# A change to a kernel

A Trainium2 kernel in raw Bass. Each change is traced through the code before it is run; then its result is given, and at the end why.

## The inputs

From the reference program:

~~~python
D_MODEL = 1024
BATCH = 1
SEQ = 256
DEPTH = 2
GRID_W = 64
CTX_LEN = 256
HEAD_DIM = 64
BRANCH_WIDTH = D_MODEL // 2
N_BRANCH = 4
DIFF_HEADS = BRANCH_WIDTH // (2 * HEAD_DIM)
NA_HEADS = BRANCH_WIDTH // HEAD_DIM
NA_KH = 8
NA_KW = 16
GQA_Q_HEADS = BRANCH_WIDTH // HEAD_DIM
GQA_KV_HEADS = 2
SWA_Q_HEADS = BRANCH_WIDTH // HEAD_DIM
SWA_KV_HEADS = 2
SWA_WINDOW = 128
Q_BLOCK = 128
D_FF = ((8 * D_MODEL // 3 + 255) // 256) * 256
FFN_RES_WEIGHT = 0.5
ROPE_THETA = 10000.0
NORM_EPS = 1e-6
N_MOD = 9
kernel_name = "hybrid_gated_branch_dit_block"
_drawn_inputs = setup_inputs
def setup_inputs(seed: int = 0) -> dict:
    key = jax.random.key(seed)
    ks = jax.random.split(key, 20)
    _, in_width = _segments()
    f32 = jnp.float32
    def w(k, shape, fan_in, mult=1.0):
        return jax.random.normal(k, shape, f32) * (mult * fan_in ** -0.5)
    def gain(k, shape):
        return 1.0 + 0.05 * jax.random.normal(k, shape, f32)
    return {
        "x": jax.random.normal(ks[0], (BATCH, SEQ, D_MODEL), f32),
        "c": jax.random.normal(ks[1], (BATCH, D_MODEL), f32),
        "ctx": jax.random.normal(ks[2], (BATCH, CTX_LEN, D_MODEL), f32),
        "c_ctx": jax.random.normal(ks[3], (D_MODEL,), f32),
        "w_mod": w(ks[4], (DEPTH, D_MODEL, N_MOD * D_MODEL), D_MODEL, 0.5),
        "b_mod": 0.02 * jax.random.normal(ks[5], (DEPTH, N_MOD * D_MODEL), f32),
        "norm_gain": gain(ks[6], (DEPTH, 6, D_MODEL)),
        "ffn_w_gate": w(ks[7], (DEPTH, 2, D_MODEL, D_FF), D_MODEL),
        "ffn_w_up": w(ks[8], (DEPTH, 2, D_MODEL, D_FF), D_MODEL),
        "ffn_w_down": w(ks[9], (DEPTH, 2, D_FF, D_MODEL), D_FF),
        "w_in": w(ks[10], (DEPTH, D_MODEL, in_width), D_MODEL),
        "w_branch": w(ks[11], (DEPTH, N_BRANCH, BRANCH_WIDTH, D_MODEL), BRANCH_WIDTH),
        "w_out": w(ks[12], (DEPTH, D_MODEL, D_MODEL), D_MODEL),
        "diff_lambda": 0.1 * jax.random.normal(ks[13], (DEPTH, 4, HEAD_DIM), f32),
        "diff_subln": gain(ks[14], (DEPTH, 2 * HEAD_DIM)),
        "na_bias": 0.1 * jax.random.normal(ks[15], (DEPTH, NA_HEADS, 2 * NA_KH - 1, 2 * NA_KW - 1), f32),
        "qk_norm": gain(ks[16], (DEPTH, 2, HEAD_DIM)),
        "sink": 0.5 * jax.random.normal(ks[17], (DEPTH, SWA_Q_HEADS), f32),
    }
def setup_inputs(seed=0):
    import zlib
    import numpy as np
    out = dict(_drawn_inputs(seed))
    spreads = {}
    factors = {'diff_lambda': 4.549,
     'diff_subln': 2.866,
     'na_bias': 32.311,
     'qk_norm': 8.0,
     'sink': 63.607}
    for name, (base, spread) in spreads.items():
        noise = np.random.default_rng([zlib.crc32(name.encode()), seed]).standard_normal(out[name].shape)
        drawn = base * np.exp(spread * noise) if base else spread * noise
        out[name] = jnp.asarray(drawn.astype(out[name].dtype))
    for name, factor in factors.items():
        out[name] = (out[name] * factor).astype(out[name].dtype)
    return out
~~~

## The kernel

This version passes the check below. Parts that the changes do not touch are left out, as marked.

~~~python
import math
from contextlib import ExitStack
import numpy as np
import concourse.bass as bass
from concourse import mybir
F32 = mybir.dt.float32
F32R = mybir.dt.float32r
ALU = mybir.AluOpType
ACT = mybir.ActivationFunctionType
AX = mybir.AxisListType
P = 128
D = 1024
DEPTH = 2
S_X = 256
S_C = 256
S_ALL = S_X + S_C
GRID_W = 64
HD = 64
KT = D // P
BW = D // 2
BT = BW // P
# ... lines 22 to 28 left out
SCALE = HD ** -0.5
MASKED = -1e30
UNIT = 8 * P
SLOTS = 4
AHEAD = 2
DOWN_K = (6, 5, 6, 5)
# ... lines 35 to 40 stand in the diff
for _name, _w in (("c", KT * 2), ("b_mod", DEPTH * MODT * 2), ("gain", DEPTH * 6 * KT), ("lam", DEPTH * 4 * HD),
                  ("subln", DEPTH), ("qk_gain", DEPTH * 2), ("sink", DEPTH * 8), ("cos", S_X), ("sin", S_X),
                  ("ident", P), ("pairs", P), ("mask", 2 * 2 * P)):
# ... lines 44 to 52 left out
    at, starts = 0, {}
# ... lines 54 to 68 left out
        self.sem, self.base = sem, base
    def at(self, k):
        return self.base + k
# ... lines 72 to 74 left out
    def new(self, name, total):
        if name not in self.sems:
            self.sems[name] = self.ctx.enter_context(self.nc.semaphore(name))
            self.counts[name] = 0
        s = Signal(self.sems[name], self.counts[name])
        self.counts[name] += total
        return s
def past(k):
    return not isinstance(k, int) or k > 0
# ... lines 84 to 90 left out
def build(nc, tokens, small, weights, w_mod, na_rows, h_kept, out, stop=None):
    STARTS, N_UNITS = unit_starts()
    with ExitStack() as ctx:
# ... lines 94 to 96 left out
        def place(name, shape, dt, at):
            return nc.alloc_sbuf_tensor_at(name, [P] + shape, dt, offset=start + at)
        KB = 1024
        at = 0
# ... lines 101 to 104 left out
        u_high = place("u_high", [KT, S_ALL], F32R, at)
        u_low = place("u_low", [KT, S_ALL], F32R, at + 16 * KB)
# ... lines 107 to 115 left out
        sq = place("sq", [2, S_ALL], F32, at); at += 4 * KB
        rstd = place("rstd", [2, S_ALL], F32, at)
        ssq = place("ssq", [S_ALL], F32, at + 2 * KB)
        na_bias = place("na_bias", [2, 2, S_X], F32, at); at += 4 * KB
        tmp = place("tmp", [2, S_ALL], F32, at); at += 4 * KB
        ones = place("ones", [P], F32, at); at += 512
        stat = place("stat", [2, 6, 2], F32, at); at += 96
        lam = place("lam", [DEPTH, 8], F32, at); at += DEPTH * 32
        eps = place("eps", [2], F32, at); at += 32
# ... lines 125 to 127 left out
        proj = place("proj", [12, S_ALL], F32, big - 16 * KB)
        at_mix = big + 8 * KB
        q_high = place("q_high", [BT, S_ALL], F32R, at_mix)
        q_low = place("q_low", [BT, S_ALL], F32R, at_mix + 8 * KB)
        k_high = place("k_high", [BT, S_ALL], F32R, at_mix + 16 * KB)
        k_low = place("k_low", [BT, S_ALL], F32R, at_mix + 24 * KB)
        v_high = place("v_high", [4, BW], F32R, at_mix + 32 * KB)
# ... lines 135 to 140 stand in the diff
        gate = place("gate", [KT, S_ALL], F32, at_mix + 64 * KB)
        acc = place("acc", [KT, S_ALL], F32, acc_at)
        silu_g = place("silu_g", [2, S_ALL], F32, acc_at)
# ... lines 144 to 146 left out
        ps = ctx.enter_context(nc.psum_tensor("ps", [P, 8, 512], F32))
        def sm(name, layer=0, n=1):
            a, w = SMALL[name]
            w //= n
            return smalls[:, a + layer * w:a + (layer + 1) * w]
# ... lines 152 to 155 left out
        pairs = sm("pairs")
        gain_of = [smv("gain", l, DEPTH, "p (a k) -> p a k", a=6) for l in range(DEPTH)]
        b_mod = smv("b_mod", pattern="p (t s) -> p t s", s=2)
        signals = Signals(nc, ctx)
# ... lines 160 to 166 left out
        bias_landed = [signals.new(f"bias_landed{i}", 0) for i in range(2)]
        h_saved = signals.new("h_saved", 0)
        h_back = signals.new("h_back", 0)
        def fetch(sp, n, width, j):
            if not isinstance(n, int) or n >= SLOTS:
                sp.wait_ge(used.sem, n - SLOTS + 1)
            src = weights[n, :, 0:width] if isinstance(n, int) else weights[bass.ds(n, 1), :, 0:width].rearrange("a p w -> (a p) w")
            sp.dma_start(raw[j][:, 0:width // P].rearrange("p a b -> p (a b)"), src).then_inc(landed[j].sem, 16)
        def split_high(act, n, n0, width=8):
            s = n0 % SLOTS
            act.wait_ge(landed[s].sem, (n0 // SLOTS + 1) * 16 + (n - n0) * (16 // SLOTS))
            act.activation(w_high[:, s, 0:width], raw[s][:, 0:width], ACT.Copy).then_inc(high_made.sem, 1)
        def split_low(dve, n, n0, width=8):
            dve.wait_ge(high_made.sem, n + 1)
# ... lines 181 to 187 stand in the diff
                for a, (w, x) in enumerate(terms):
                    if before:
# ... lines 190 to 200 stand in the diff
        mod_landed = [signals.new(f"mod_landed{i}", 0) for i in range(2)]
        mod_used = signals.new("mod_used", 0)
        mod_added = signals.new("mod_added", 0)
# ... lines 204 to 211 left out
        def mod_unit(pe, q, q0, w, c, half, behind):
            if c == 0 and (not isinstance(q, int) or q >= 2 * behind):
                pe.wait_ge(mod_added.sem, q - behind)
            for k in range(KT):
                done = pe.matmul(ps[:, 4 + half, 2 * c:2 * c + 2], w[:, k], silu_c[:, k], start=k == 0, stop=k == KT - 1)
# ... lines 217 to 225 left out
        stages = []
# ... lines 227 to 266 left out
        class Norm(Stage):
# ... lines 268 to 277 left out
            def scalar(self, act):
                T = self.T
                for k in range(KT):
                    if self.h_ready:
                        act.wait_ge(self.h_ready.sem, self.h_ready.at(k + 1))
                    if past(k - 1):
                        act.wait_ge(self.summed.sem, self.summed.at(k - 1))
                    act.activation(sq[:, k % 2, 0:T], h[:, k, 0:T], ACT.Square).then_inc(self.squared.sem, 1)
                make_rstd(act, self.summed, KT, self.rstd_steps, ps[:, 7, 0:T], rstd[:, 0, 0:T], 1.0 / D)
                for k in range(KT):
                    act.wait_ge(self.scaled.sem, self.scaled.at(k + 1))
                    for s, a, b in segments(T):
                        i = act.activation(u_high[:, k, a:b], tmp[:, k % 2, a:b], ACT.Identity,
# ... lines 291 to 296 stand in the diff
                        pe.wait_ge(ones_set.sem, ones_set.at(1))
                    pe.matmul(ps[:, 7, 0:self.T], ones[:, :], sq[:, k % 2, 0:self.T], start=k == 0, stop=k == KT - 1)\
                        .then_inc(self.summed.sem, 1)
            def vector(self, dve):
# ... lines 301 to 307 left out
                def scale(k):
# ... lines 309 to 324 left out
        def make_rstd(act, source, count, steps, total, into, scale, step=0):
            act.wait_ge(source.sem, source.at(count))
            act.activation(into, total, ACT.Ln, scale=scale, bias=eps[:, 0:1]).then_inc(steps.sem, 1)
            act.wait_ge(steps.sem, steps.at(step + 1))
            act.activation(into, into, ACT.Exp, scale=-0.5).then_inc(steps.sem, 1)
# ... lines 330 to 470 left out
        class Residual(Stage):
# ... lines 472 to 483 left out
            def vector(self, dve):
# ... lines 485 to 503 left out
                for k in range(KT):
# ... lines 505 to 507 left out
                    dve.tensor_tensor(h[:, k, 0:self.T], h[:, k, 0:self.T], tmp[:, k % 2, 0:self.T], ALU.add).then_inc(self.h_ready.sem, 1)
        class Branch(Stage):
            def __init__(self, layer, index, T, norm, before):
                self.l, self.index, self.b, self.T, self.norm, self.before = layer, index, BRANCHES[index], T, norm, before
                b = self.b
                self.nk = N_K[b]
                self.tiles = BT + 2 * self.nk
                self.roped, self.normed = b != "B", b == "C"
# ... lines 516 to 524 stand in the diff
                if follows:
# ... lines 526 to 534 stand in the diff
                else:
                    self.staged, self.staged_at = before.taken, len(before.window)
                self.taken = signals.new("product_taken", len(self.window))
# ... lines 538 to 556 left out
                self.probs = signals.new("probs_ready", J)
                self.flipped = signals.new("probs_turned", J)
                self.pt_high = signals.new("probs_high_made", J)
# ... lines 560 to 574 stand in the diff
                if b in "BD":
# ... lines 576 to 593 stand in the diff
                def four(i, base):
                    for c in range(4):
                        n = n1 + base + c
                        if past(4 * i + base + c - 1):
                            pe.wait_ge(self.projected.sem, self.projected.at(4 * i + base + c - 1))
                        w = W[base + c]
                        product(pe, n + 4 * i, n, [(ps[:, 6 + c % 2, 0:w], [(k, k) for k in range(KT)])],
                                lambda k: u_high[:, k, 0:w], lambda k: u_low[:, k, 0:w],
# ... lines 602 to 618 stand in the diff
                if c >= 2:
                    pe.wait_ge(self.merged.sem, self.merged.at(2 * c - 2))
# ... lines 621 to 623 left out
            def tensor(self, pe):
                b, T, J = self.b, self.T, self.J
                if not self.before:
                    self.first_projections(pe)
                else:
                    pe.wait_ge(self.before.y_ready.sem, self.before.y_ready.at(self.before.y_count))
                pe.wait_ge(self.staged.sem, self.staged.at(self.staged_at))
                for tt in range(4):
# ... lines 632 to 650 stand in the diff
                    pe.wait_ge(self.before.merged.sem, self.before.merged.at(KT))
                def scores(j):
                    t, q, key, nkeys = self.steps[j]
# ... lines 654 to 656 left out
                    for s in range(2):
                        rows = slice(s * HD, (s + 1) * HD)
# ... lines 659 to 670 left out
                def mix(j):
                    t, q, key, nkeys = self.steps[j]
# ... lines 673 to 679 stand in the diff
                        for a, (c, vv, pp) in enumerate(terms):
                            m = pe.matmul(ps[:, 4 + j % 2, s * P:(s + 1) * P], vv[:, key // P + c, vt * P:(vt + 1) * P],
# ... lines 682 to 721 stand in the diff
                    act.wait_ge(self.head_summed.sem, self.head_summed.at(i - 1))
                act.activation(sq[:, i % 2, 0:W], proj[:, slot, 0:W], ACT.Square).then_inc(self.head_squared.sem, 1)
            def high_of_qk(self, act, i):
                slot, W, hi, lo = self.prep[i]
                if self.roped:
                    act.wait_ge(self.turned.sem, self.turned.at(i + 1))
                act.activation(hi[:, 0:W], proj[:, slot, 0:W], ACT.Copy).then_inc(self.part_high.sem, 1)
            def scalar(self, act):
                b, T, J = self.b, self.T, self.J
                if not self.before:
                    n1 = STARTS[self.l, "Aproj"]
                    W = [T] * BT + [S_ALL] * 2 * self.nk
                    act.wait_ge(h_saved.sem, h_saved.at(16 * (self.l + 1)))
                    def four(i, base):
                        for c in range(4):
# ... lines 737 to 739 left out
                            slot = 4 * i + base + c
# ... lines 741 to 746 left out
                for tt in range(4):
                    act.wait_ge(self.v_turned.sem, self.v_turned.at(tt + 1))
# ... lines 749 to 764 stand in the diff
                    for i in items:
                        self.high_of_qk(act, i)
                def exps(j):
# ... lines 768 to 774 left out
                    for s in range(2):
                        e = act.activation(prob[:, j % 2, s, 0:nkeys], ps[:, s, 0:nkeys], ACT.Exp,
                                           bias=stat[:, j % 2, 1, s:s + 1], scale=SCALE, accum_out=stat[:, j % 2, 2, s:s + 1])
                    e.then_inc(self.expd.sem, 1)
                def high_of_probs(j):
                    nkeys, ns = self.steps[j][3], 1 if b == "A" else 2
                    act.wait_ge(self.flipped.sem, self.flipped.at(j + 1))
                    if past(j):
                        act.wait_ge(self.mixed.sem, self.mixed.at(j))
                    act.activation(pt_high[:, 0:ns, 0:nkeys], ps[:, 2:2 + ns, 0:nkeys], ACT.Copy).then_inc(self.pt_high.sem, 1)
                def high_of_out(j):
# ... lines 786 to 847 stand in the diff
                dve.wait_ge(used.sem, self.n_mix + c + 1)
                for r in range(2):
                    m = 2 * c + r
                    z = ps[:, b0 + r, 0:T]
                    if self.index == 0:
                        dve.scalar_tensor_tensor(out=acc[:, m, 0:T], in0=gate[:, m, 0:T], scalar=1.0, in1=z,
                                                 op0=ALU.add, op1=ALU.mult).then_inc(self.merged.sem, 1)
# ... lines 855 to 861 left out
            def vector(self, dve):
                b, T, J = self.b, self.T, self.J
# ... lines 864 to 869 left out
                dve.wait_ge(self.staged.sem, self.staged.at(self.staged_at))
                for tt in range(4):
# ... lines 872 to 910 stand in the diff
                    dve.wait_ge(self.maxed.sem, self.maxed.at(j + 1))
                    if b == "D":
                        sink = smv("sink", self.l, DEPTH, "p (t s) -> p t s", s=2)[:, t]
                        dve.scalar_tensor_tensor(out=stat[:, j % 2, 5], in0=stat[:, j % 2, 0], scalar=SCALE, in1=sink,
                                                 op0=ALU.mult, op1=ALU.max).then_inc(self.sums.sem, 1)
                        dve.wait_ge(self.sums.sem, self.sums.at(3 * j + 1))
                        dve.tensor_tensor(stat[:, j % 2, 3], sink, stat[:, j % 2, 5], ALU.subtract).then_inc(self.sunk.sem, 1)
                        dve.tensor_scalar(stat[:, j % 2, 1], stat[:, j % 2, 5], -1.0, None, ALU.mult).then_inc(self.shifted.sem, 1)
                    else:
                        dve.tensor_scalar(stat[:, j % 2, 1], stat[:, j % 2, 0], -SCALE, None, ALU.mult).then_inc(self.shifted.sem, 1)
                def scale_probs(j):
                    nkeys = self.steps[j][3]
                    st = stat[:, j % 2]
                    total = st[:, 2]
# ... lines 925 to 937 left out
                    else:
                        dve.reciprocal(st[:, 3], total).then_inc(self.sums.sem, 1 if b == "D" else 3)
                        dve.wait_ge(self.sums.sem, self.sums.at(3 * j + 3))
# ... lines 941 to 943 left out
                def low_of_probs(j):
                    nkeys, ns = self.steps[j][3], 1 if b == "A" else 2
                    dve.wait_ge(self.pt_high.sem, self.pt_high.at(j + 1))
                    dve.tensor_tensor(pt_low[:, 0:ns, 0:nkeys], ps[:, 2:2 + ns, 0:nkeys], pt_high[:, 0:ns, 0:nkeys], ALU.subtract)\
                        .then_inc(self.pt_low.sem, 1)
# ... lines 949 to 988 stand in the diff
            def pool(self, pool):
                if not self.before:
                    pool.wait_ge(self.norm.ready.sem, self.norm.ready.at(KT))
                    pool.dma_start(h_kept, h[:, :, :]).then_inc(h_saved.sem, 16)
                if self.roped:
                    for i, (slot, W, hi, lo) in enumerate(self.prep):
                        x = proj[:, slot, 0:S_X]
                        pool.wait_ge(self.shuffled.sem, self.shuffled.at(i + 1))
                        pool.tensor_tensor(x, x, sm("cos"), ALU.mult).then_inc(self.cosined.sem, 1)
# ... lines 998 to 1057 left out
        h_ready = None
# ... lines 1059 to 1120 left out
        def _(act):
# ... lines 1122 to 1127 left out
        def _(dve):
# ... lines 1129 to 1131 left out
            for st in stages:
                st.vector(dve)
        @block.tensor
# ... lines 1135 to 1140 stand in the diff
    widths = [("a_q", BW), ("a_k", BW), ("a_v", BW), ("b_q", BW), ("b_k", BW), ("b_v", BW),
              ("c_q", BW), ("c_k", P), ("c_v", P), ("d_q", BW), ("d_k", P), ("d_v", P)] + [(f"gate{i}", D) for i in range(4)]
    seg, at = {}, 0
# ... lines 1144 to 1155 left out
    _, total = unit_starts()
    weights = np.zeros((total, P, UNIT), f)
# ... lines 1158 to 1206 left out
    cos, sin = np.cos(ang), np.sin(ang)
    row = np.arange(P) % HD
    part, half, fr = row // 32, row % 32 // 16, row % 16
# ... lines 1210 to 1217 left out
    rows = S_X // GRID_W
# ... lines 1219 to 1227 left out
def kernel(**inputs):
# ... lines 1229 to 1232 left out
    for name, v in lay_out(inputs).items():
        v = np.ascontiguousarray(v, dtype=np.float32)
        arrays[f"in_{name}"] = v
        args.append(nc.dram_tensor(f"in_{name}", v.shape, F32, kind="ExternalInput").ap())
    args.append(nc.dram_tensor("h_kept", (P, KT, S_ALL), F32, kind="Internal").ap())
    args.append(nc.dram_tensor("out_tokens", (P, KT, S_X), F32, kind="ExternalOutput").ap())
# ... lines 1239 to 1242 left out
~~~

## The check

Each version is built for the chip and then run in the instruction-level simulator with its race detector on. The run must end, and the outputs must be finite and agree with the reference within bounds. A version can fail by a data race, a semaphore race, a deadlock, NaN or inf, wrong values, a read of memory that it has not written, or a refusal by the build. The simulator fills memory that was never written with NaN and refuses most reads of bytes that still belong to an earlier tile.

## Change 1, to the kernel above

~~~diff
--- before.py
+++ after.py
@@ -35,6 +35,8 @@
 DOWN_WIDTH = max(DOWN_K) * P
 MOD_FIRST = 2 * KT
 BRANCHES = "ABCD"
+AHEAD_OF = {True: (4, 2, 3, 2), False: (4, 3, 4, 3)}
+BEHIND_OF = (2, 1, 1, 1)
 N_K = {"A": BT, "B": BT, "C": 1, "D": 1}
 SMALL = {}
 _at = 0
@@ -135,6 +137,8 @@
         v_low = place("v_low", [4, BW], F32R, at_mix + 40 * KB)
         a_high = place("a_high", [KT, S_ALL], F32R, at_mix + 16 * KB)
         a_low = place("a_low", [KT, S_ALL], F32R, at_mix + 32 * KB)
+        o_a = place("o_a", [BT, S_ALL], F32, at_mix)
+        head_rstd = place("head_rstd", [4, S_ALL], F32, at_mix + 48 * KB)
         pt_high = place("pt_high", [2, 4 * P], F32R, at_mix + 48 * KB)
         pt_low = place("pt_low", [2, 4 * P], F32R, at_mix + 52 * KB)
         prob = place("prob", [2, 2, S_ALL], F32, at_mix + 56 * KB)
@@ -181,7 +185,7 @@
             s = n0 % SLOTS
             dve.tensor_tensor(w_low[s][:, 0:width], raw[s][:, 0:width],
                               w_high[:, s, 0:width], ALU.subtract).then_inc(low_made.sem, 1)
-        def product(pe, n, n0, outs, x_high, x_low, first=True, last=True, before=None):
+        def product_high(pe, n, n0, outs, x_high, x_low, first=True, before=None):
             s = n0 % SLOTS
             pe.wait_ge(high_made.sem, n + 1)
             for o, terms in outs:
@@ -190,11 +194,16 @@
                         before(x)
                     pe.matmul(o, w_high[:, s, w], x_high(x), start=first and a == 0, stop=False)
                     pe.matmul(o, w_high[:, s, w], x_low(x), start=False, stop=False)
+        def product_low(pe, n, n0, outs, x_high, last=True):
+            s = n0 % SLOTS
             pe.wait_ge(low_made.sem, n + 1)
             for o, terms in outs:
                 for a, (w, x) in enumerate(terms):
                     done = pe.matmul(o, w_low[s][:, w], x_high(x), start=False, stop=last and a == len(terms) - 1)
             done.then_inc(used.sem, 1)
+        def product(pe, n, n0, outs, x_high, x_low, first=True, last=True, before=None):
+            product_high(pe, n, n0, outs, x_high, x_low, first, before)
+            product_low(pe, n, n0, outs, x_high, last)
         def split_next(act_or_dve, f, n, n0, width=8):
             if n0 + AHEAD < N_UNITS:
                 f(act_or_dve, n + AHEAD, n0 + AHEAD, width)
@@ -291,6 +300,9 @@
                                            bias=mod[:, self.shift + k, s:s + 1])
                     i.then_inc(self.high.sem, 1)
             def tensor(self, pe):
+                if self.h_ready:
+                    self.sums(pe)
+            def sums(self, pe):
                 for k in range(KT):
                     pe.wait_ge(self.squared.sem, self.squared.at(k + 1))
                     if self.l == 0 and self.j == 0 and k == 0:
@@ -516,9 +528,11 @@
                 self.prep = [(BT + i, S_ALL, k_high[:, i], k_low[:, i]) for i in range(self.nk)]
                 self.prep += [(i, T, q_high[:, i], q_low[:, i]) for i in range(BT)]
                 n = len(self.prep)
-                self.steps = [(t, q, 0, S_ALL) for t in range(BT) for q in (0, P)]
-                if T > S_X:
-                    self.steps += [(t, q, S_X, S_C) for t in range(BT) for q in (S_X, S_X + P)]
+                self.steps = []
+                for t in range(BT):
+                    self.steps += [(t, q, 0, S_ALL) for q in (0, P)]
+                    if T > S_X:
+                        self.steps += [(t, q, S_X, S_C) for q in (S_X, S_X + P)]
                 J = self.J = len(self.steps)
                 follows = BRANCHES[index + 1] if index + 1 < len(BRANCHES) else None
                 self.window = [("gate", m, T) for m in range(KT)]
@@ -526,9 +540,19 @@
                     self.window += [("proj", t, T if t < BT else S_ALL) for t in range(BT + 2 * N_K[follows])]
                 self.n_window = STARTS[layer, b + "window"]
                 self.n_mix = STARTS[layer, b + "mix"]
-                self.ahead = (2 if T > S_X else 4) if before else 4
-                rest = len(self.window) - self.ahead
-                self.share = [(self.ahead + rest * j // J, self.ahead + rest * (j + 1) // J) for j in range(J)]
+                self.ahead = AHEAD_OF[T > S_X][index]
+                self.behind = BEHIND_OF[index]
+                weights = [2]
+                for _, _, key, _ in self.steps:
+                    weights += [3, 3] if key == 0 else [2, 2]
+                parts = [(w, part) for w in range(self.ahead, len(self.window) - self.behind) for part in ("high", "low")]
+                self.points, total, done, upto = [], sum(weights), 0, 0
+                for weight in weights:
+                    upto += weight
+                    end = len(parts) * upto // total
+                    self.points.append(parts[done:end])
+                    done = end
+                self.points.append([(w, part) for w in range(len(self.window) - self.behind, len(self.window)) for part in ("high", "low")])
                 if not before:
                     self.projected = signals.new("projected", self.tiles)
                     self.staged, self.staged_at = self.projected, self.tiles
@@ -560,15 +584,15 @@
                 self.pt_low = signals.new("probs_low_made", J)
                 self.mixed = signals.new("values_mixed", J)
                 self.o_high = signals.new("branch_high_made", J)
-                self.o_low = signals.new("branch_low_made", J)
+                self.o_low = signals.new("branch_low_made", J if b != "A" else 0)
                 sub = BT if b == "A" else 0
-                self.sub_joined = signals.new("sub_joined", sub)
                 self.sub_squared = signals.new("sub_squared", sub)
                 self.sub_summed = signals.new("sub_summed", sub)
                 self.sub_rstd = signals.new("sub_rstd", 2 * sub)
                 self.sub_scaled = signals.new("sub_scaled", sub)
                 self.sub_high = signals.new("sub_high_made", sub)
                 self.sub_low = signals.new("sub_low_made", sub)
+                self.o_done = self.o_high if b == "A" else self.o_low
                 self.y_ready, self.y_count = (self.sub_low, BT) if b == "A" else (self.o_low, J)
                 self.gated = signals.new("branch_gated", KT if index else 0)
                 self.merged = signals.new("branch_merged", KT)
@@ -576,18 +600,24 @@
                     self.masked = signals.new("scores_biased" if b == "B" else "scores_masked", 8)
             def carriers(self):
                 keys, queries = list(range(self.nk)), list(range(self.nk, len(self.prep)))
-                out = []
+                out, rotated = [], keys + queries
                 if self.before:
                     for c in range(BT):
-                        mine = [i for i in keys if (i + BT - self.nk) == c]
-                        out.append(("mix", c, mine))
-                    keys = []
+                        turn = [i for i in rotated if min(i, BT - 1) == c] if self.b == "D" else []
+                        out.append(("mix", c, turn, [] if self.normed else [i for i in keys if i + BT - self.nk == c]))
+                    if not self.normed:
+                        keys = []
+                    if self.b == "D":
+                        rotated = []
                 items = keys + queries
+                n = self.ahead - (self.b == "C")
                 for g in range(self.ahead):
-                    out.append(("gate", g, items[len(items) * g // self.ahead:len(items) * (g + 1) // self.ahead]))
+                    turn = rotated[4 * g:4 * g + 4]
+                    h = g - (self.b == "C")
+                    out.append(("gate", g, turn, items[len(items) * h // n:len(items) * (h + 1) // n] if h >= 0 else []))
                 return out
             def head_items(self, c):
-                return [i for i in range(len(self.prep)) if self.normed and min(i // 2, BT - 1) == c]
+                return [i for i in range(len(self.prep)) if self.normed and i // 2 == c]
             def first_projections(self, pe):
                 W = [self.T] * BT + [S_ALL] * 2 * self.nk
                 n1 = STARTS[self.l, "Aproj"]
@@ -602,17 +632,23 @@
                                 before=(lambda k: pe.wait_ge(self.norm.ready.sem, self.norm.ready.at(k + 1))) if base + c == 0 else None)
                 four(0, 0)
                 repeat(pe, 2, lambda i: four(i, BT))
-            def window_unit(self, pe, w):
+            def window_part(self, pe, w, part):
                 kind, t, W = self.window[w]
                 n = self.n_window + w
+                outs = [(ps[:, 6 + w % 2, 0:W], [(k, k) for k in range(KT)])]
+                if part == "low":
+                    product_low(pe, n, n, outs, lambda k: u_high[:, k, 0:W])
+                    return
                 if w >= 2:
                     pe.wait_ge(self.taken.sem, self.taken.at(w - 1))
                 elif self.before:
                     pe.wait_ge(self.before.merged.sem, self.before.merged.at(6))
                 else:
                     pe.wait_ge(self.projected.sem, self.projected.at(self.tiles))
-                product(pe, n, n, [(ps[:, 6 + w % 2, 0:W], [(k, k) for k in range(KT)])],
-                        lambda k: u_high[:, k, 0:W], lambda k: u_low[:, k, 0:W])
+                product_high(pe, n, n, outs, lambda k: u_high[:, k, 0:W], lambda k: u_low[:, k, 0:W])
+            def window_parts(self, pe, point):
+                for w, part in self.points[point]:
+                    self.window_part(pe, w, part)
             def mix_unit(self, pe, c):
                 if c == 0:
                     pe.wait_ge(self.taken.sem, self.taken.at(len(self.window)))
@@ -632,19 +668,20 @@
                     for c in range(self.nk):
                         v = pe.transpose(ps[:, tt, c * P:(c + 1) * P], proj[:, BT + self.nk + c, tt * P:(tt + 1) * P], ident)
                     v.then_inc(self.v_turned.sem, 1)
-                for kind, c, _ in self.carriers():
+                for kind, c, _, _ in self.carriers():
                     if kind == "gate":
-                        self.window_unit(pe, c)
+                        self.window_part(pe, c, "high")
+                        self.window_part(pe, c, "low")
                         continue
                     self.before.mix_unit(pe, c)
                     for i in self.head_items(c):
                         pe.wait_ge(self.head_squared.sem, self.head_squared.at(i + 1))
-                        if i < 2:
+                        if i < 4:
                             pe.wait_ge(self.v_low.sem, self.v_low.at(i + 1))
                         else:
-                            pe.wait_ge(self.head_rstd.sem, self.head_rstd.at(2 * (i - 2) + 2))
+                            pe.wait_ge(self.head_rstd.sem, self.head_rstd.at(i - 3))
                         W = self.prep[i][1]
-                        pe.matmul(ps[:, i % 2, 0:W], pairs, sq[:, i % 2, 0:W], start=True, stop=True).then_inc(self.head_summed.sem, 1)
+                        pe.matmul(ps[:, i % 4, 0:W], pairs, sq[:, i % 2, 0:W], start=True, stop=True).then_inc(self.head_summed.sem, 1)
                 pe.wait_ge(self.part_low.sem, self.part_low.at(len(self.prep)))
                 pe.wait_ge(self.v_low.sem, self.v_low.at(4))
                 if self.before:
@@ -673,7 +710,7 @@
                     vt = t if self.nk == BT else 0
                     pe.wait_ge(self.pt_low.sem, self.pt_low.at(j + 1))
                     if past(j - 1):
-                        pe.wait_ge(self.o_low.sem, self.o_low.at(j - 1))
+                        pe.wait_ge(self.o_done.sem, self.o_done.at(j - 1))
                     for s in range(1 if b == "A" else 2):
                         terms = [(c, vv, pp) for c in range(nkeys // P)
                                  for vv, pp in ((v_high, pt_high), (v_high, pt_low), (v_low, pt_high))]
@@ -682,40 +719,52 @@
                                           pp[:, s, c * P:(c + 1) * P], start=a == 0, stop=a == len(terms) - 1)
                     m.then_inc(self.mixed.sem, 1)
                 scores(0)
+                self.window_parts(pe, 0)
                 for j in range(J):
-                    a, z = self.share[j]
-                    half = (a + z + 1) // 2
                     if j + 1 < J:
                         scores(j + 1)
-                    for w in range(a, half):
-                        self.window_unit(pe, w)
+                    self.window_parts(pe, 1 + 2 * j)
                     flip(j)
                     if j:
                         mix(j - 1)
-                    for w in range(half, z):
-                        self.window_unit(pe, w)
+                    self.window_parts(pe, 2 + 2 * j)
                 mix(J - 1)
+                self.window_parts(pe, 2 * J + 1)
                 if b == "A":
                     for t in range(BT):
                         pe.wait_ge(self.sub_squared.sem, self.sub_squared.at(t + 1))
-                        if past(t - 1):
-                            pe.wait_ge(self.sub_rstd.sem, self.sub_rstd.at(2 * (t - 2) + 2))
-                        pe.matmul(ps[:, t % 2, 0:T], ones[:, :], sq[:, t % 2, 0:T], start=True, stop=True).then_inc(self.sub_summed.sem, 1)
+                        pe.matmul(ps[:, t, 0:T], ones[:, :], sq[:, t % 2, 0:T], start=True, stop=True).then_inc(self.sub_summed.sem, 1)
+            def window_splits(self, eng, f, point):
+                for w, part in self.points[point]:
+                    if part == "high":
+                        split_next(eng, f, self.n_window + w, self.n_window + w)
+            def window_results(self, act, point):
+                for w, part in self.points[point]:
+                    if part == "high":
+                        split_next(act, split_high, self.n_window + w, self.n_window + w)
+                    else:
+                        self.window_taken(act, w)
             def window_taken(self, act, w):
                 kind, t, W = self.window[w]
                 n = self.n_window + w
-                split_next(act, split_high, n, n)
                 act.wait_ge(used.sem, n + 1)
                 if kind == "gate":
                     i = act.activation(gate[:, t, 0:W], ps[:, 6 + w % 2, 0:W], ACT.Tanh, scale=0.5)
                 else:
                     i = act.activation(proj[:, t, 0:W], ps[:, 6 + w % 2, 0:W], ACT.Copy)
                 i.then_inc(self.taken.sem, 1)
-            def head_norm(self, act, i):
-                W = self.prep[i][1]
-                if past(i - 1):
-                    act.wait_ge(self.head_normed.sem, self.head_normed.at(i - 1))
-                make_rstd(act, self.head_summed, i + 1, self.head_rstd, ps[:, i % 2, 0:W], rstd[:, i % 2, 0:W], 1.0 / HD, 2 * i)
+            def heads_rstd(self, act):
+                n = len(self.prep)
+                for i in range(n):
+                    act.wait_ge(self.head_summed.sem, self.head_summed.at(i + 1))
+                    W = self.prep[i][1]
+                    act.activation(self.rstd_of(i)[:, 0:W], ps[:, i % 4, 0:W], ACT.Ln, scale=1.0 / HD, bias=eps[:, 0:1]).then_inc(self.head_rstd.sem, 1)
+                for i in range(n):
+                    act.wait_ge(self.head_rstd.sem, self.head_rstd.at(i + 1))
+                    r = self.rstd_of(i)[:, 0:self.prep[i][1]]
+                    act.activation(r, r, ACT.Exp, scale=-0.5).then_inc(self.head_rstd.sem, 1)
+            def rstd_of(self, i):
+                return head_rstd[:, i] if i < 4 else rstd[:, 0]
             def head_square(self, act, i):
                 slot, W, _, _ = self.prep[i]
                 if past(i - 1):
@@ -749,16 +798,16 @@
                     act.activation(v_high[:, tt, 0:self.nk * P], ps[:, tt, 0:self.nk * P], ACT.Copy).then_inc(self.v_high.sem, 1)
                 for i in self.head_items(0):
                     self.head_square(act, i)
-                for kind, c, items in self.carriers():
+                for kind, c, _, items in self.carriers():
                     if kind == "mix":
                         n = self.before.n_mix + c
                         split_next(act, split_high, n, n)
-                        for i in self.head_items(c):
-                            self.head_norm(act, i)
-                        if c + 1 < BT:
-                            for i in self.head_items(c + 1):
-                                self.head_square(act, i)
+                        for i in self.head_items(c + 1):
+                            self.head_square(act, i)
+                        if self.normed and c == 2:
+                            self.heads_rstd(act)
                     else:
+                        split_next(act, split_high, self.n_window + c, self.n_window + c)
                         if c == 0 and self.before:
                             act.wait_ge(self.before.merged.sem, self.before.merged.at(KT))
                         self.window_taken(act, c)
@@ -786,62 +835,64 @@
                     t, q, _, _ = self.steps[j]
                     act.wait_ge(self.mixed.sem, self.mixed.at(j + 1))
                     if b == "A":
-                        o = act.activation(q_high[:, t, q:q + P], ps[:, 4 + j % 2, 0:P], ACT.Copy)
+                        o = act.activation(o_a[:, t, q:q + P], ps[:, 4 + j % 2, 0:P], ACT.Copy)
                     else:
                         for s in range(2):
                             rows = slice(s * HD, (s + 1) * HD)
                             o = act.activation(q_high[rows, t, q:q + P], ps[rows, 4 + j % 2, s * P:(s + 1) * P], ACT.Copy)
                     o.then_inc(self.o_high.sem, 1)
                 exps(0)
+                self.window_results(act, 0)
                 for j in range(J):
-                    a, z = self.share[j]
-                    half = (a + z + 1) // 2
                     if j + 1 < J:
                         exps(j + 1)
-                    for w in range(a, half):
-                        self.window_taken(act, w)
+                    self.window_results(act, 1 + 2 * j)
+                    high_of_probs(j)
                     if j:
                         high_of_out(j - 1)
-                    high_of_probs(j)
-                    for w in range(half, z):
-                        self.window_taken(act, w)
+                    self.window_results(act, 2 + 2 * j)
                 high_of_out(J - 1)
+                self.window_results(act, 2 * J + 1)
                 if b == "A":
+                    act.wait_ge(self.o_high.sem, self.o_high.at(J))
                     for t in range(BT):
-                        act.wait_ge(self.sub_joined.sem, self.sub_joined.at(t + 1))
                         if past(t - 1):
                             act.wait_ge(self.sub_summed.sem, self.sub_summed.at(t - 1))
-                        act.activation(sq[:, t % 2, 0:T], prob[:, t // 2, t % 2, 0:T], ACT.Square).then_inc(self.sub_squared.sem, 1)
-                        if t:
-                            self.sub_norm(act, t - 1)
-                    self.sub_norm(act, BT - 1)
+                        act.activation(sq[:, t % 2, 0:T], o_a[:, t, 0:T], ACT.Square).then_inc(self.sub_squared.sem, 1)
                     for t in range(BT):
-                        act.wait_ge(self.sub_scaled.sem, self.sub_scaled.at(t + 1))
+                        act.wait_ge(self.sub_summed.sem, self.sub_summed.at(t + 1))
+                        act.activation(head_rstd[:, t, 0:T], ps[:, t, 0:T], ACT.Ln, scale=1.0 / P, bias=eps[:, 0:1]).then_inc(self.sub_rstd.sem, 1)
+                    for t in range(BT):
+                        act.wait_ge(self.sub_rstd.sem, self.sub_rstd.at(t + 1))
+                        act.activation(head_rstd[:, t, 0:T], head_rstd[:, t, 0:T], ACT.Exp, scale=-0.5).then_inc(self.sub_rstd.sem, 1)
+                    act.wait_ge(self.sub_scaled.sem, self.sub_scaled.at(BT))
+                    for t in range(BT):
                         act.activation(q_high[:, t, 0:T], prob[:, t // 2, t % 2, 0:T], ACT.Copy).then_inc(self.sub_high.sem, 1)
-            def sub_norm(self, act, t):
-                if past(t - 1):
-                    act.wait_ge(self.sub_scaled.sem, self.sub_scaled.at(t - 1))
-                make_rstd(act, self.sub_summed, t + 1, self.sub_rstd, ps[:, t % 2, 0:self.T], rstd[:, t % 2, 0:self.T], 1.0 / P, 2 * t)
-            def rope(self, dve, i):
-                slot = self.prep[i][0]
-                x, r = proj[:, slot, 0:S_X], sq[:, i % 4 // 2, i % 2 * S_X:(i % 2 + 1) * S_X]
-                if past(i - 3):
-                    dve.wait_ge(self.turned.sem, self.turned.at(i - 3))
-                dve.stream_shuffle(r, x, [(p + 16) % 32 for p in range(32)]).then_inc(self.shuffled.sem, 1)
-                dve.wait_ge(self.shuffled.sem, self.shuffled.at(i + 1))
-                dve.tensor_tensor(r, r, sm("sin"), ALU.mult).then_inc(self.sined.sem, 1)
-                dve.wait_ge(self.cosined.sem, self.cosined.at(i + 1))
-                dve.wait_ge(self.sined.sem, self.sined.at(i + 1))
-                dve.tensor_tensor(x, x, r, ALU.add).then_inc(self.turned.sem, 1)
+            def ropes(self, dve, items):
+                def buffer(i):
+                    return sq[:, i % 4 // 2, i % 2 * S_X:(i % 2 + 1) * S_X]
+                for i in items:
+                    if past(i - 3):
+                        dve.wait_ge(self.turned.sem, self.turned.at(i - 3))
+                    dve.stream_shuffle(buffer(i), proj[:, self.prep[i][0], 0:S_X], [(p + 16) % 32 for p in range(32)])\
+                        .then_inc(self.shuffled.sem, 1)
+                for i in items:
+                    dve.wait_ge(self.shuffled.sem, self.shuffled.at(i + 1))
+                    dve.tensor_tensor(buffer(i), buffer(i), sm("sin"), ALU.mult).then_inc(self.sined.sem, 1)
+                for i in items:
+                    x = proj[:, self.prep[i][0], 0:S_X]
+                    dve.wait_ge(self.cosined.sem, self.cosined.at(i + 1))
+                    dve.wait_ge(self.sined.sem, self.sined.at(i + 1))
+                    dve.tensor_tensor(x, x, buffer(i), ALU.add).then_inc(self.turned.sem, 1)
             def low_of_qk(self, dve, i):
                 slot, W, hi, lo = self.prep[i]
                 dve.wait_ge(self.part_high.sem, self.part_high.at(i + 1))
                 dve.tensor_tensor(lo[:, 0:W], proj[:, slot, 0:W], hi[:, 0:W], ALU.subtract).then_inc(self.part_low.sem, 1)
             def head_scale(self, dve, i):
                 slot, W, _, _ = self.prep[i]
-                dve.wait_ge(self.head_rstd.sem, self.head_rstd.at(2 * i + 2))
+                dve.wait_ge(self.head_rstd.sem, self.head_rstd.at(len(self.prep) + i + 1))
                 g = smv("qk_gain", self.l, DEPTH)[:, (1 if slot >= BT else 0):(2 if slot >= BT else 1)]
-                dve.scalar_tensor_tensor(out=proj[:, slot, 0:W], in0=proj[:, slot, 0:W], scalar=g, in1=rstd[:, i % 2, 0:W],
+                dve.scalar_tensor_tensor(out=proj[:, slot, 0:W], in0=proj[:, slot, 0:W], scalar=g, in1=self.rstd_of(i)[:, 0:W],
                                          op0=ALU.mult, op1=ALU.mult).then_inc(self.head_normed.sem, 1)
             def merge(self, dve, c):
                 b0, T = 6 - 2 * (c % 2), self.T
@@ -872,39 +923,38 @@
                     dve.wait_ge(self.v_high.sem, self.v_high.at(tt + 1))
                     w = self.nk * P
                     dve.tensor_tensor(v_low[:, tt, 0:w], ps[:, tt, 0:w], v_high[:, tt, 0:w], ALU.subtract).then_inc(self.v_low.sem, 1)
-                heads_scaled = False
-                for kind, c, items in self.carriers():
+                for kind, c, turn, items in self.carriers():
                     if kind == "mix":
                         n = self.before.n_mix + c
                         split_next(dve, split_low, n, n)
-                        for i in self.head_items(c):
-                            self.head_scale(dve, i)
                         self.before.merge(dve, c)
+                        if self.normed and c == BT - 1:
+                            for i in range(len(self.prep)):
+                                self.head_scale(dve, i)
                     else:
                         n = self.n_window + c
                         split_next(dve, split_low, n, n)
-                    if items and self.normed and not heads_scaled:
-                        dve.wait_ge(self.head_normed.sem, self.head_normed.at(len(self.prep)))
-                        heads_scaled = True
+                        if self.normed and c == 0:
+                            dve.wait_ge(self.head_normed.sem, self.head_normed.at(len(self.prep)))
+                    self.ropes(dve, turn)
                     for i in items:
-                        if self.roped:
-                            self.rope(dve, i)
                         self.low_of_qk(dve, i)
                 def row_max(j):
                     t, q, key, nkeys = self.steps[j]
+                    f = sum(step[2] == 0 for step in self.steps[:j])
                     both = ps[:, 0:2]
                     dve.wait_ge(self.scored.sem, self.scored.at(j + 1))
                     if b == "B" and key == 0:
-                        n = self.l * 8 + j
-                        dve.wait_ge(bias_landed[j % 2].sem, 16 * (n // 2 + 1))
-                        dve.scalar_tensor_tensor(out=both[:, :, 0:S_X], in0=na_bias[:, j % 2], scalar=1.0 / SCALE,
+                        n = self.l * 8 + f
+                        dve.wait_ge(bias_landed[f % 2].sem, 16 * (n // 2 + 1))
+                        dve.scalar_tensor_tensor(out=both[:, :, 0:S_X], in0=na_bias[:, f % 2], scalar=1.0 / SCALE,
                                                  in1=both[:, :, 0:S_X], op0=ALU.mult, op1=ALU.add).then_inc(self.masked.sem, 1)
-                        dve.wait_ge(self.masked.sem, self.masked.at(j + 1))
+                        dve.wait_ge(self.masked.sem, self.masked.at(f + 1))
                     if b == "D" and key == 0:
                         a = P - q
                         m = smv("mask", pattern="p (i s k) -> p i s k", i=2, s=2)[:, q // P]
                         dve.tensor_tensor(both[:, :, a:a + P], both[:, :, a:a + P], m, ALU.add).then_inc(self.masked.sem, 1)
-                        dve.wait_ge(self.masked.sem, self.masked.at(j + 1))
+                        dve.wait_ge(self.masked.sem, self.masked.at(f + 1))
                     if past(j - 1):
                         dve.wait_ge(self.probs.sem, self.probs.at(j - 1))
                     dve.tensor_reduce(stat[:, j % 2, 0], both[:, :, 0:nkeys], AX.X, ALU.max).then_inc(self.maxed.sem, 1)
@@ -949,40 +999,32 @@
                 def low_of_out(j):
                     t, q, _, _ = self.steps[j]
                     dve.wait_ge(self.o_high.sem, self.o_high.at(j + 1))
-                    if b == "A":
-                        o = dve.tensor_tensor(q_low[:, t, q:q + P], ps[:, 4 + j % 2, 0:P], q_high[:, t, q:q + P], ALU.subtract)
-                    else:
-                        for s in range(2):
-                            rows = slice(s * HD, (s + 1) * HD)
-                            o = dve.tensor_tensor(q_low[rows, t, q:q + P], ps[rows, 4 + j % 2, s * P:(s + 1) * P],
-                                                  q_high[rows, t, q:q + P], ALU.subtract)
+                    for s in range(2):
+                        rows = slice(s * HD, (s + 1) * HD)
+                        o = dve.tensor_tensor(q_low[rows, t, q:q + P], ps[rows, 4 + j % 2, s * P:(s + 1) * P],
+                                              q_high[rows, t, q:q + P], ALU.subtract)
                     o.then_inc(self.o_low.sem, 1)
-                def splits(first, last):
-                    for w in range(first, last):
-                        split_next(dve, split_low, self.n_window + w, self.n_window + w)
                 row_max(0)
+                self.window_splits(dve, split_low, 0)
                 scale_probs(0)
                 for j in range(J):
-                    a, z = self.share[j]
-                    half = (a + z + 1) // 2
                     if j + 1 < J:
                         row_max(j + 1)
-                    splits(a, half)
+                    self.window_splits(dve, split_low, 1 + 2 * j)
                     if j + 1 < J:
                         scale_probs(j + 1)
-                    if j:
+                    low_of_probs(j)
+                    if j and b != "A":
                         low_of_out(j - 1)
-                    low_of_probs(j)
-                    splits(half, z)
-                low_of_out(J - 1)
+                    self.window_splits(dve, split_low, 2 + 2 * j)
+                if b != "A":
+                    low_of_out(J - 1)
+                self.window_splits(dve, split_low, 2 * J + 1)
                 if b == "A":
-                    dve.wait_ge(self.o_low.sem, self.o_low.at(J))
                     for t in range(BT):
-                        dve.tensor_tensor(prob[:, t // 2, t % 2, 0:T], q_high[:, t, 0:T], q_low[:, t, 0:T], ALU.add).then_inc(self.sub_joined.sem, 1)
-                    for t in range(BT):
-                        dve.wait_ge(self.sub_rstd.sem, self.sub_rstd.at(2 * t + 2))
-                        dve.scalar_tensor_tensor(out=prob[:, t // 2, t % 2, 0:T], in0=prob[:, t // 2, t % 2, 0:T], scalar=lam[:, self.l, 6:7],
-                                                 in1=rstd[:, t % 2, 0:T], op0=ALU.mult, op1=ALU.mult).then_inc(self.sub_scaled.sem, 1)
+                        dve.wait_ge(self.sub_rstd.sem, self.sub_rstd.at(BT + t + 1))
+                        dve.scalar_tensor_tensor(out=prob[:, t // 2, t % 2, 0:T], in0=o_a[:, t, 0:T], scalar=lam[:, self.l, 6:7],
+                                                 in1=head_rstd[:, t, 0:T], op0=ALU.mult, op1=ALU.mult).then_inc(self.sub_scaled.sem, 1)
                     for t in range(BT):
                         dve.wait_ge(self.sub_high.sem, self.sub_high.at(t + 1))
                         dve.tensor_tensor(q_low[:, t, 0:T], prob[:, t // 2, t % 2, 0:T], q_high[:, t, 0:T], ALU.subtract).then_inc(self.sub_low.sem, 1)
@@ -1135,6 +1177,7 @@
         def _(pe):
             pe.wait_ge(ones_set.sem, ones_set.at(2))
             pe.wait_ge(loaded.sem, loaded.at(32))
+            stages[1].sums(pe)
             for st in stages:
                 st.tensor(pe)
 def segments_of_w_in():
~~~

### Trace

1. Hunks in order.
- Constants: `AHEAD_OF`, `BEHIND_OF`.
- Placement: `o_a` at `at_mix` (8 KB, the bytes of `q_high`), `head_rstd` at `at_mix + 48 KB` (8 KB, the bytes of `pt_high` and `pt_low`).
- `product` is split into `product_high` and `product_low`.
- `Norm.tensor` calls `sums` only with `h_ready`; `stages[1].sums(pe)` is hoisted to the start of the PE stream; bank 7.
- `steps` becomes t-major; `points` replaces `share`.
- `sub_joined` goes, `o_low` is sized 0 for A, `o_done` is added.
- `carriers` returns four fields with a separate `turn` list; `head_items` uses `i // 2`.
- `window_unit` becomes `window_part`; head sums move to banks `i % 4`.
- ACT: `window_results`, `heads_rstd`, a new sub-norm using `o_a` and `head_rstd`.
- DVE: `rope` becomes `ropes`, `head_scale` has a new index, `row_max` uses `f`, the A tail is rewritten.

2. `o_a` over `q_high`. `high_of_out(j)` writes `o_a[:, t, q:q + P]` after `mixed.at(j + 1)`. Step j's scores have read that slice by then, and no later A step with the same t reads the same q. The last rewrite of `q_high` waits `sub_scaled.at(BT)`, after the DVE has read all of `o_a`. This closes.

3. `head_rstd` over the `pt` buffers. In A, ACT first waits `o_high.at(J)`, which follows every mix. The DVE tail reads `head_rstd` before `sub_scaled`, which ACT waits on. In C it is written in the carriers, after PE has waited for B's `y_ready` and produced `head_summed`. C's own `pt_high` comes after `head_normed`. This closes.

4. Head sums in C: `prep` has 5 items. `head_items` gives 0,1 / 2,3 / 4. Item 4 returns to bank 0 and waits `head_rstd.at(1)`, the Ln of item 0. ACT reaches `heads_rstd` at c=2, after squaring item 4 at c=1. That square waits `head_summed.at(3)`, which PE gives after mix 1. The Exp of item i is increment `5 + i + 1`, which `head_scale` waits for. No cycle.

5. Step order and `f`. For T=512, J=16 and the key-0 steps for t=0 are j=0,1, then 4,5. `f` runs 0..7, so `masked` still totals 8 and `bias_landed[f % 2]` is waited for in the order t, q. This agrees with the old order of loads.

6. `points`: for T=512 the weights are one 2, then pairs of 3 or 2, so 1+2J=33 entries, and the appended tail is index 33 = `2 * J + 1`. PE, ACT and DVE index the same lists. A high part is followed by its low part in list order. ACT's `window_taken` sits at the low part's point, so it waits for `used` only where PE has issued `product_low`. This closes.

7. Hoisted sums. PE now waits for `squared` before stage 0's matmuls. Whether ACT can reach its squares before stage 0's PE results lies in left-out lines (the ACT stream and the first stage). Bank 7 is not one of `ps[:, 4 + half]`. Nothing is asserted from this place.

8. `carriers` and `ropes` per branch. Old DVE code:
`if self.roped:` / `self.rope(dve, i)`.
New DVE code: `self.ropes(dve, turn)` with no condition, and `ropes` has none inside. Is `turn` empty for B, where `self.roped` is false?
- A: `rotated` = items 0..7; g=0 gives 0..3, g=1 gives 4..7. Four buffers in `sq`; item 4 waits `turned.at(1)`. Sound.
- C: `rotated` = 0..4; g=0 gives 0..3, g=1 gives 4. Its `items` are shifted by one gate. Sound.
- D: the mix carriers take 0, 1, 2, then 3 and 4; `if self.b == "D": rotated = []` empties the rest.
- B: `out, rotated = [], keys + queries` gives 8 items. The mix `turn` is `[]` because b is not D. `keys = []` rebinds only `keys`. `rotated` stays full, so gate g=0 gets `turn = rotated[0:4]` = 0,1,2,3.
So `turn` is not empty for B.

9. Running B's g=0 on the DVE. Four `stream_shuffle` instructions increment `shuffled`. Four sine multiplies increment `sined`. Then comes `dve.wait_ge(self.cosined.sem, self.cosined.at(i + 1))` for i=0. The printed incrementer of `cosined` is `pool.tensor_tensor(x, x, sm("cos"), ALU.mult).then_inc(self.cosined.sem, 1)`, under `if self.roped:`. For B the pool skips it. B therefore has no producer of its own for this wait.

10. Could another stage satisfy it? Semaphores are shared by name, with a base taken from `counts`. For the old kernel to pass, B, which never roped, would have to add 0 to these counts if it declares them. The declarations are in left-out lines. B's `cosined.at(1)` would then equal C's `cosined.at(1)`. The pool could give it only by entering C's loop, where `shuffled.at(1)` is already met by B's stray shuffle. That requires the pool to pass the rest of B's `pool` without needing the DVE. The rest of that method is left out. If it issues B's `na_bias` loads there, paced by `masked`, the pool cannot leave B: `masked` comes from `row_max`, which the DVE reaches only after the carriers. The DVE then waits on the pool and the pool on the DVE.

11. If the pool does run ahead, its C item 1 writes `proj[:, 0]` after `shuffled.at(2)`. ACT's B `high_of_qk(4)` reads `proj[:, 0]` with no `turned` wait, since `self.roped` is false. That would be a data race, and B's queries would be rotated as well. No branch of this leads to a correct result.

12. Remaining place: `low_of_out` is skipped for A and `o_done` is `o_high`, so mix j in banks 4 and 5 waits only for ACT's copy, the sole reader. This closes.

13. Weighing. The stray rotation in B is certain on every schedule: the DVE waits for a cosine product that the pool does not make for B. The first failure met is most likely a hang in layer 0's branch B at `cosined.at(1)`. A data race between pool and ACT on `proj` is the alternative if the pool is free to enter C early. The hoisted sums are a lesser, unproved risk of the same kind. The forecast is a deadlock.

Verdict before the run: it deadlocks (chance of passing: 4 in 100).

### Result

The version deadlocked.

~~~text
DeadlockException: Deadlock detected!
simulate(): machine quiescent with 16 timeline(s) still parked — deadlock:
  Core 0: DVE waits for PL, PL waits for DVE.
  The program has branches, so an instruction said to be still to come may never run.
  Core 0: DVE is stuck at I-4749 (EventSemaphore, just before kernel.py:886): rope_cosine (Sem153) is 8 and must be >= 9. PL I-810 (TensorTensor, kernel.py:1039) would add 1, but comes 6 instructions after I-798, where PL is stuck; 27 more instructions would add to it.
  Core 0: PL is stuck at I-798 (DMACopy, kernel.py:1045): scores_biased (Sem178) is 0 and must be >= 1. DVE I-4800 (TensorScalarPtr, kernel
~~~

## Trying a fix

Steps 8 to 10 found it: unroped B keeps `rotated` full. The DVE waits for `rope_cosine` 9 over A's 8; PL's bias DMA waits for `scores_biased` 1, due from a later DVE instruction. `carriers` must hand B no turns. The message is cut in its last line.

~~~diff
--- before.py
+++ after.py
@@ -601,5 +601,5 @@
             def carriers(self):
                 keys, queries = list(range(self.nk)), list(range(self.nk, len(self.prep)))
-                out, rotated = [], keys + queries
+                out, rotated = [], keys + queries if self.roped else []
                 if self.before:
                     for c in range(BT):
~~~

With `rotated` empty, B's DVE skips `ropes`, reaches `row_max` and gives the `masked` increment that PL awaits; stray shuffles no longer upset the shared counts. A, C and D keep their turns. What the deadlock hid remains: C's shared `head_rstd` bytes, and D's rotations between merges, which could block if left-out pool lines serve those merges first. The printed waits close, so passing is more likely than not. Chance of passing: 85 in 100.

The patched version passed the check.

The run confirms that with no turns for B the kernel ends and agrees with the reference in the simulator; the patched version was not run on a chip. The patch cures the fault and gives up no part of the change. A guard on `self.ropes(dve, turn)` would serve too. That PL's copy loads the bias rests on a left-out line. The hoisted sums and `head_rstd` had no run of their own.

## Why change 1 failed

A wait needs a producer that can run before it; this follows from the code, and the deadlock confirms it. Before the change, `if self.roped:` guarded both `self.rope(dve, i)` on the DVE and the cosine product on the pool, so B had neither the wait nor its producer. On a chip (not run) the same two waits cannot be met; the Trainium skill's page on debugging hangs names unsatisfiable semaphore waits as a cause of hangs.

The trace in hindsight. Steps 8 and 9 decided it, and they hold. Step 5 puts j=4,5 under t=0; they are the key-0 steps of t=1, and its count of `f` is unaffected. Step 10 rested on left-out lines for B's declarations and the pool's bias loads, and said so. The message bears out the base that it inferred for B's wait and the pool held at a DMA. That B's own declaration adds 0 the message does not show; this remains the trace's inference from the old kernel's pass. Step 11's race needed the pool to run on into C, which the message rules out for this run. Step 7's doubt about the hoisted `stages[1].sums(pe)` also lay in left-out lines; the patched version keeps that line and passes, which settles it for the simulator only.

To carry over. When a guarded per-item call becomes an unguarded call over a list, work out that list for each branch the guard used to exclude, and check that every wait in the call still gets its increments there from a producer, on whichever engine, that can run before the wait is passed.
